# A change to a kernel

A Trainium2 kernel in raw Bass. Each change is traced through the code before it is run; then its result is given, and at the end why.

## The inputs

From the reference program:

~~~python
D_MODEL = 1024
BATCH = 1
SEQ = 1024
DEPTH = 1
N_BRANCHES = 4
BRANCH_WIDTH = D_MODEL // 4
RMS_EPS = 1e-6
CONV_WIDTH = 4
GLA_HEADS = 4
GLA_DV = BRANCH_WIDTH // GLA_HEADS
GLA_DK = GLA_DV // 2
GLA_RANK = 16
GLA_GATE_NORM = 16.0
GLA_CHUNK = 64
GLA_QK_W = GLA_HEADS * GLA_DK
GLA_V_W = GLA_HEADS * GLA_DV
LRU_WIDTH = BRANCH_WIDTH
LRU_BLOCKS = 4
LRU_C = 8.0
DIFF_HEADS = 4
DIFF_DV = BRANCH_WIDTH // DIFF_HEADS
DIFF_DH = DIFF_DV // 2
DIFF_QK_W = DIFF_HEADS * 2 * DIFF_DH
DIFF_V_W = DIFF_HEADS * DIFF_DV
Q_BLOCK = 128
GDN_HEADS = 4
GDN_DK = BRANCH_WIDTH // GDN_HEADS
GDN_DV = BRANCH_WIDTH // GDN_HEADS
GDN_CHUNK = 64
GDN_QK_W = GDN_HEADS * GDN_DK
GDN_V_W = GDN_HEADS * GDN_DV
IN_SPLITS = (GLA_QK_W, GLA_QK_W, GLA_V_W, GLA_V_W, 2 * GLA_RANK,
             LRU_WIDTH, LRU_WIDTH,
             DIFF_QK_W, DIFF_QK_W, DIFF_V_W,
             2 * GDN_QK_W + GDN_V_W, GDN_V_W, 4 * GDN_HEADS)
D_IN = sum(IN_SPLITS)
MEM_LEN = 256
XATTN_HEADS = 4
TOP_K = 2
~~~

The reference program's inputs, by name, type and shape:

~~~text
x: float32 [1, 1024, 1024]
mem: float32 [1, 256, 1024]
mix_norm: float32 [1, 1024]
w_in: float32 [1, 1024, 3120]
gla_lr_up: float32 [1, 2, 16, 128]
gla_lr_bias: float32 [1, 2, 128]
gla_norm: float32 [1, 64]
lru_conv_w: float32 [1, 4, 256]
lru_conv_b: float32 [1, 256]
lru_w_a: float32 [1, 2, 4, 64, 64]
lru_b_a: float32 [1, 2, 256]
lru_w_x: float32 [1, 2, 4, 64, 64]
lru_b_x: float32 [1, 2, 256]
lru_lambda: float32 [1, 2, 256]
diff_lq1: float32 [1, 32]
diff_lk1: float32 [1, 32]
diff_lq2: float32 [1, 32]
diff_lk2: float32 [1, 32]
diff_norm: float32 [1, 64]
gdn_conv_w: float32 [1, 4, 768]
gdn_a_log: float32 [1, 2, 4]
gdn_dt_bias: float32 [1, 2, 4]
gdn_norm: float32 [1, 64]
merge_w: float32 [1, 4, 1024, 1024]
merge_b: float32 [1, 4, 1024]
branch_up: float32 [1, 4, 256, 1024]
mix_out: float32 [1, 1024, 1024]
xattn_norm: float32 [1, 1024]
mem_norm: float32 [1, 1024]
xattn_wq: float32 [1, 1024, 1024]
xattn_wkv: float32 [1, 1024, 2048]
xattn_wo: float32 [1, 1024, 1024]
moe_norm: float32 [1, 1024]
moe_w_group: float32 [1, 1024, 4]
moe_b_group: float32 [1, 4]
moe_w_expert: float32 [1, 1024, 32]
moe_b_expert: float32 [1, 32]
moe_w1: float32 [1, 32, 1024, 512]
moe_w3: float32 [1, 32, 1024, 512]
moe_w2: float32 [1, 32, 512, 1024]
final_norm: float32 [1024]
~~~

## The kernel

This version passes the check below. Parts that the changes do not touch are left out, as marked.

~~~python
import math
from contextlib import ExitStack
import concourse.bass as bass
from concourse import mybir
P = 128
T = 1024
D = 1024
KT = D // P
TT = T // P
NH = 4
WS = 256.0
GSCALE = 1 / 16
# ... lines 13 to 18 left out
NE = 32
# ... lines 20 to 23 left out
NOV = (2 * T - 1) // P
# ... lines 25 to 29 left out
U32 = mybir.dt.uint32
# ... lines 31 to 57 left out
        self.sem, self.name, self.n, self.known, self.found = sem, name, 0, known, {}
    def mark(self, *key):
        self.n += 1
        assert key not in self.found, (self.name, key)
        self.found[key] = self.n
        return self.sem, 1
    def at(self, *key):
        if self.known is None:
            return self.sem, 1
        return self.sem, self.known[self.name][key]
    def last(self):
        return self.sem, self.n
def plan_panels(A):
# ... lines 71 to 79 left out
    def tm(name):
# ... lines 81 to 132 left out
def plan_schedule(panels):
    order = []
    at = [0]
    index = {p["name"]: i for i, p in enumerate(panels)}
# ... lines 137 to 161 left out
        for step in between:
# ... lines 163 to 197 left out
    gdn = [("fin", "diff")] + [None] * 8 + [("gdn_scal",)] + [None] * 2 + [("fin_tr", "diff")] + [None] * 2 + [("gdn_gam",)] + [None] * 2 + [("gdn_rows",)] + [None] * 2
    gdn += [("gdn_conv", "nq")] + [None] * 8 + [("gdn_silu", "nq")] + [None] * 3 + [("gdn_ss", "nq")] + [None] * 5
    gdn += [("gdn_conv", "nk"), ("gdn_norm", "nq")] + [None] * 8 + [("gdn_silu", "nk")] + [None] * 3 + [("gdn_ss", "nk")] + [None] * 5
    gdn += [("gdn_norm", "nk"), ("gdn_conv", "nv"), None, ("gdn_tm", "nk")] + [None] * 7
    gdn += [("gdn_silu", "nv"), ("gdn_first",)] + [None] * 2 + [("gdn_tm", "nv"), None]
# ... lines 203 to 218 stand in the diff
    again = [x for tt in range(TT) for x in (None, ("x_again", tt))]
    dense(*merge(3), between=[("fin", "gdn"), ("fin_gate", "gdn")] + [None] * 11 + [("early_in",), ("fin_tr", "gdn"), ("mem_again",)]
# ... lines 221 to 225 left out
    for tt in range(TT):
        late += [("norm_tile", "x1", tt)] + [None] * 3
    late += [None] * (64 + 32 + 18 - late.count(None))
    last = 2 * NH - 1
# ... lines 230 to 242 left out
def build(nc, A, out, known):
# ... lines 244 to 254 left out
    with ExitStack() as ctx:
        def sem(name):
            return ctx.enter_context(nc.semaphore(name))
        def counter(name):
            if name not in counters:
                counters[name] = Counter(sem(name), name, known)
            return counters[name]
        SB = ctx.enter_context(nc.sbuf_tensor("arena", [P, 52992], F32))
        PS = ctx.enter_context(nc.psum_tensor("psum", [P, 8, 512], F32))
        def f32(off, *shape):
            n = 1
            for s in shape:
                n *= s
            v = SB[:, off:off + n]
            if len(shape) == 2:
                v = v.rearrange("p (a b) -> p a b", b=shape[1])
            if len(shape) == 3:
                v = v.rearrange("p (a b c) -> p a b c", b=shape[1], c=shape[2])
            return v
# ... lines 274 to 283 left out
        at = [0]
# ... lines 285 to 304 left out
        BR = take(0)
# ... lines 306 to 335 left out
        LXP = SB[:, o:o + 2056].rearrange("p (a b) -> p a b", b=1028)
        LU = f32(o + 2056, 2, T)
        LG_ = f32(o + 4104, 2, T)
# ... lines 339 to 341 left out
        GQK = f32(BR, 2, T)
# ... lines 343 to 357 left out
        DQT = (f16(BR, 2, T), f16(BR + 1024, 2, T))
        DKT = (f16(BR + 2048, 2, T), f16(BR + 3072, 2, T))
# ... lines 360 to 380 left out
        UN = BR + 11776
        LQ_OFF = (UN, YP_OFF + 2048)
        LQ = [f32(o, 2048) for o in LQ_OFF]
        NLT = [[f32(o + 1024 * d, NH, P) for d in range(2)] for o in LQ_OFF]
# ... lines 385 to 391 stand in the diff
        XZC = [f32(BR + 10752 + 512 * s, 16, 32) for s in range(2)]
        INV_OFF = (BR + 8192, BR + 2048)
        NU = [f32(o, 32, 32) for o in INV_OFF]
        NUT = [f32(o + 1024, 32, 32) for o in INV_OFF]
        RAW = [SB[:, o:o + 2056].rearrange("p (a b) -> p a b", b=1028) for o in (UN, BR + 8184)]
        RAW_OF = {"nq": RAW[0], "nk": RAW[1], "nv": RAW[0]}
        NVF = f32(UN + 2056, 2, T)
        NSQ = f32(UN + 4104, 2, T)
        NZT = f32(BR + 2048, TT, 256)
        NTMP = f32(UN + 2048, TT, 256)
        assert UN + 7680 <= 52992, UN
# ... lines 403 to 412 left out
        GAS = n_gas.rearrange("p (d c h) -> p d c h", d=2, c=TT)
        GROWS = n_tmp.rearrange("p (k n) -> p k n", k=2)[0:64]
        BES = n_bes.rearrange("p (d c h) -> p d c h", d=2, c=TT)
# ... lines 416 to 442 left out
        SLOT = f32(o + 480, 2, TT)
        SLOTU = f32(o + 496, 2 * TT).bitcast(U32)
        IDX = f32(o + 512, NBLK).bitcast(U32)
# ... lines 446 to 452 stand in the diff
        XT2 = [tuple(f16(BR + 16384 + 1024 * s + 512 * q, KT, P) for q in range(2)) for s in range(2)]
        XN = [f32(H_OFF + 16384 + 1024 * tt, D) for tt in range(TT)]
# ... lines 455 to 468 left out
        r_gm, r_gs, r_m1, r_m2, r_x, r_ex, r_wm = (f32(o + 224 + 8 * j, TT) for j in range(7))
# ... lines 470 to 482 left out
        def bc(ap, *shape):
            return ap.broadcast_to(list(shape))
# ... lines 485 to 520 left out
        stack_in = [sem(f"diff_stack_in{h}") for h in range(NH)]
# ... lines 522 to 544 left out
        gates = [n for n, k in enumerate(kind_of) if k[0] == "gate" and n not in kept]
# ... lines 546 to 554 left out
        early = [n for n in gates if kind_of[n][1] == 3 and kind_of[n][2] in EARLY]
        def early_gate(kind):
            return f32(BR + 4096 * kind[3] + 512 * kind[2], 512)
        gate_out = [sem(f"early_gate_out{s}") for s in range(2)]
        gate_in = sem("early_gates_in")
        par_in = sem("params_in")
        N_PAR = 4
        x_in = [sem(f"x_in{tt}") for tt in range(TT)]
        x_again = sem("x_again")
        mem_in = sem("mem_in")
        gain_in = sem("gain_in")
        GAINS = ["x", "mem", "x1", "x2"]
        lq_out = [sem(f"gdn_lq_out{s}") for s in range(2)]
        lq_in = [sem(f"gdn_lq_in{s}") for s in range(2)]
        rows_out = sem("gdn_rows_out")
        gam_in = [sem(f"gdn_gam_in{s}") for s in range(2)]
        eg_in = sem("gdn_eg_in")
        diag_out = [sem(f"gdn_diag_out{b}") for b in range(2)]
        diag_in = [sem(f"gdn_diag_in{b}") for b in range(2)]
        inv_out = [sem(f"gdn_inv_out{b}") for b in range(2)]
        xhat_out = [sem(f"xhat_out{tt}") for tt in range(TT)]
        wr_in = sem("router_w_in")
        LAST_MM = len(kind_of) - 1
        w_in = [[sem(f"w{n}_in{half}") for half in range(2)] for n in (1, 3, 2)]
        w_hi = [sem(f"w{n}_hi") for n in (1, 3, 2)]
        w_lo = [sem(f"w{n}_lo") for n in (1, 3, 2)]
        rows_in = [sem(f"rows_in{s}") for s in range(2)]
        y_out = [sem(f"y_out{s}") for s in range(2)]
        pe_xt, pe_a1, pe_a3, pe_gt, pe_y = (sem(f"expert_pe_{n}") for n in ("xt", "a1", "a3", "gt", "y"))
        pe_used = (pe_a1, pe_a3, pe_y)
        act_sl, act_xt, act_gt, act_y = (sem(f"expert_act_{n}") for n in ("silu", "xt", "gt", "y"))
        vec_g, vec_xt, vec_gt = (sem(f"expert_vec_{n}") for n in ("g", "xt", "gt"))
        y_in = [sem(f"y_in{tt}") for tt in range(TT)]
        out_done = sem("out_done")
        spare_rows = sem("spare_rows")
        low_again = sem("low_rows_again")
        low_in = [sem(f"low_rows_in{tt}") for tt in range(TT)]
        def after(eng, semaphore, value):
            if not (isinstance(value, int) and value <= 0):
                eng.wait_ge(semaphore, value)
# ... lines 595 to 619 left out
        def make_lo(e, m, half):
            nc.vector.wait_ge(w_hi[m], 2 * e + half + 1)
            hi, lo = pieces(e, m)
            nc.vector.scalar_tensor_tensor(half_of(lo, half), half_of(XLAND[m], half), WS, half_of(hi, half),
                                           ALU.mult, ALU.subtract).then_inc(w_lo[m], 1)
        def beyond(eng, body):
            number = eng.value_load(OVI[0:1, 16:17], min_val=0, max_val=NOV)
# ... lines 627 to 633 stand in the diff
                what = step[0]
                if what == "mm":
# ... lines 636 to 652 left out
                    of = len(items) if kind[0] == "up" else len(items) // 4
# ... lines 654 to 767 left out
                elif what == "diff_qk":
                    u = step[1]
                    h, qt = divmod(u, TT)
# ... lines 771 to 794 left out
                elif what == "diff_pv":
                    u = step[1]
                    h, qt = divmod(u, TT)
# ... lines 798 to 1071 left out
            def block_beyond(e, j):
# ... lines 1073 to 1080 left out
        def _(sp):
            for step in schedule:
# ... lines 1083 to 1101 left out
                elif step[0] == "diff_stack":
# ... lines 1103 to 1109 left out
                    for m in range(2):
                        rows_of = slice(64 * (h % 2) + 32 * m, 64 * (h % 2) + 32 * m + 32)
                        for j in range(4):
                            to = slice(32 * j, 32 * j + 32)
                            sp.dma_start(KSTACK[h % 2][to, m, :], DKT[j % 2][rows_of, h // 2, :]).then_inc(stack_in[h], 16)
                            sp.dma_start(QSTACK[h % 2][to, m, :], DQT[j // 2][rows_of, h // 2, :]).then_inc(stack_in[h], 16)
                elif step[0] == "early_in":
                    sp.wait_ge(*counter("vec_fin").at("done", "gdn"))
# ... lines 1118 to 1121 left out
                elif step[0] == "x_again":
                    tt = step[1]
                    if tt == 0:
                        sp.wait_ge(*counter("pe_fin").at("tr", "gdn", 1))
# ... lines 1126 to 1145 left out
            sp.dma_start(gain_row, A["gains"][4].partition_broadcast(P)).then_inc(gain_in, 16)
            def load(e, m, done):
                for half in range(2):
                    sp.wait_ge(w_lo[m], 2 * done - 1 + half)
                    sp.dma_start(half_of(XLAND[m], half).unsqueeze(1), WSRC[m][:, bass.ds(e, 1), half * (KT, KT, KE)[m] // 2:(half + 1) * (KT, KT, KE)[m] // 2])\
                        .then_inc(w_in[m][half], 16)
            def ahead(e, s, n):
                for m in range(2):
                    if not (isinstance(e, int) and e >= NE - 2):
                        load(e + 2, m, e + 2)
# ... lines 1156 to 1168 stand in the diff
                sp.dma_start(out[tt * P:tt * P + P, :], XH_OUT[tt]).then_inc(out_done, 16)
            sp.wait_ge(out_done, 16 * TT)
        landed, n_land = {}, [0] * NLAND
        for i, p in enumerate(panels):
# ... lines 1173 to 1177 left out
        def _(act):
            S = nc.scalar
            for step in schedule:
# ... lines 1181 to 1190 left out
                elif what == "evac":
# ... lines 1192 to 1199 left out
                    if n in kept:
                        if n == kept[0]:
                            act.wait_ge(*counter("vec_gdn").at("state", TT - 1, 1))
                        S.activation(early_gate(kind), bank, ACT.Tanh, scale=0.5 / WS,
                                     bias=half_b[:, 8 * kind[1] + kind[2]:8 * kind[1] + kind[2] + 1]).then_inc(*e.mark(n))
                    elif name == "gate":
# ... lines 1206 to 1208 left out
                        elif gate_no[n] >= 2:
                            act.wait_ge(*counter("vec_evac").at(up_of(gates[gate_no[n] - 2])))
# ... lines 1211 to 1243 left out
                    elif name != "up":
# ... lines 1245 to 1251 left out
                        elif name in ("lx", "nq", "nk", "nv"):
                            base = LXP if name == "lx" else RAW_OF[name]
                            dst, src = base[:, kind[1], 2 + kind[2] * 512:2 + kind[2] * 512 + 512], bank
                        else:
                            base = {"lg": LG_, "gqk": GQK, "dq": DQT[0], "dk": DKT[0]}[name]
# ... lines 1257 to 1478 left out
                elif what == "diff_pv":
                    u = step[1]
                    h, qt = divmod(u, TT)
# ... lines 1482 to 1497 left out
                elif what == "gdn_ss":
                    s = step[1]
                    a, v, q = counter("act_gdnp"), counter("vec_gdnp"), counter("pe_gdn")
                    if s != "nv":
# ... lines 1502 to 1508 left out
                        S.activation(NSQ, NSQ, ACT.Exp, scale=-0.5, bias=lneighth if s == "nq" else 0.0).then_inc(*a.mark("rn", s))
                elif what == "gdn_tm":
                    s = step[1]
                    a, v, q = counter("act_gdnp"), counter("vec_gdnp"), counter("pe_gdn")
                    if s != "nq":
                        for j in range(4):
                            act.wait_ge(*q.at("tm", s, j))
                            S.activation((NKT if s == "nk" else NVT)[:, 2 * j:2 * j + 2, :],
                                         PS[:, 2 + j, :].rearrange("p (c n) -> p c n", c=2), ACT.Copy).then_inc(*a.mark("tm", s, j))
                elif what == "gdn_scal":
# ... lines 1519 to 1524 left out
                    S.activation(n_t[1], n_t[1], ACT.Exp).then_inc(*a.mark("e"))
                    S.activation(n_al, rows[:, R_ALOG:R_ALOG + 8], ACT.Exp).then_inc(*a.mark("al"))
                elif what == "gdn_gam":
                    a, v = counter("act_gdnp"), counter("vec_gdnp")
                    act.wait_ge(*counter("pe_gdn").at("gam"))
                    S.activation(n_eg, PS[:, 6, 0:192], ACT.Exp).then_inc(*a.mark("eg"))
                elif what == "gdn_rows":
                    a = counter("act_gdnp")
                    act.wait_ge(*counter("pe_gdn").at("rows"))
                    S.activation(GROWS[:, 0, :], PS[0:64, 6, 256:384], ACT.Copy).then_inc(*a.mark("rows"))
                    S.activation(GROWS[:, 1, :], PS[0:64, 6, 256:384], ACT.Exp).then_inc(*a.mark("egrows"))
                    act.wait_ge(*a.at("egrows"))
                    S.dma_start(A["gdn_rows"].rearrange("k r n -> r k n"), GROWS).then_inc(rows_out, 16)
                elif what == "gdn_first":
# ... lines 1539 to 1564 stand in the diff
                            for b in range(4):
                                bp = slice(32 * b, 32 * b + 32)
                                u0 = 16 * d + 4 * ((i ^ d) % 4)
                                S.activation(GDIAG[i // 4][bp, u0:u0 + 4, :], NLT[i % 2][d][bp, :, bp], ACT.Copy)\
                                    .then_inc(*a.mark("diag", i, d, b))
                elif what == "gdn_c":
                    i, part = step[1:]
                    a, v, q = (counter(f"{e}_gdn") for e in ("act", "vec", "pe"))
                    for d in range(2):
                        c = i if d == 0 else TT - 1 - i
                        if part == 0:
# ... lines 1576 to 1579 left out
                            for u in range(2):
                                r0 = 32 * d + 4 * c + 2 * u
                                S.dma_start(NQD[d][64 * u:64 * u + 64], A["gdn_rows"][1, r0:r0 + 2].partition_broadcast(64)).then_inc(eg_in, 16)
                        elif part in (2, 3):
                            rows_y, cols_y = OFF[d]
                            if part == 2:
                                act.wait_ge(*q.at("y", i, d, 6))
                                S.activation(NY[d][rows_y, :, cols_y], PS[rows_y, 2 + 3 * d, :].rearrange("p (h n) -> p h n", h=NH)[:, :, cols_y],
                                             ACT.Copy, scale=-1.0).then_inc(*a.mark("yn", i, d, 6))
                            else:
                                act.wait_ge(*q.at("zy", i, d, 6))
                                S.activation(NZ_[d][cols_y, :, rows_y], PS[cols_y, 4 + 3 * d, :].rearrange("p (h n) -> p h n", h=NH)[:, :, rows_y],
# ... lines 1592 to 1597 left out
                            act.wait_ge(*q.at("o", i, d))
                            S.activation(NO[:, c, :], PS[:, 2 + 3 * d, 0:256], ACT.Copy).then_inc(*a.mark("o", i, d))
                elif what == "gdn_out":
                    i = step[1]
                    act.wait_ge(*counter("vec_gdn").at("qt", i, 1))
                    for d in range(2):
                        S.dma_start(A["gdn_lq"][i ^ d, :, 1024 * d:1024 * d + 1024], LQ[i % 2][:, 1024 * d:1024 * d + 1024]).then_inc(lq_out[i % 2], 16)
                elif what == "gdn_ship":
                    b = step[1]
                    act.wait_ge(*counter("act_gdn").at("diag", 4 * b + 3, 1, 3))
                    S.dma_start(A["gdn_diag"][b].rearrange("u (p c) -> p u c", c=32), GDIAG[b]).then_inc(diag_out[b], 16)
                elif what == "gdn_read":
# ... lines 1610 to 1614 left out
                    else:
                        act.wait_ge(*counter("act_gdn").at("dt", 1, 1))
                    for d, m in enumerate((NUT[b], NU[b])):
                        S.dma_start(m[64 * d:64 * d + 64].rearrange("p r c -> p (r c)"),
# ... lines 1619 to 1625 stand in the diff
                                        m[64 * d:64 * d + 64].rearrange("p r c -> p (r c)")).then_inc(inv_out[b], 16)
                elif what == "gdn_load":
# ... lines 1628 to 1631 left out
                    if i < 2:
                        act.wait_ge(*counter("act_gdn").at("diag", TT - 2 + i, 1, 3))
# ... lines 1634 to 1636 left out
                elif what == "gdn_load_inv":
# ... lines 1638 to 1643 left out
                    for n in range(2):
                        S.dma_start(XZC[s][:, 8 * n:8 * n + 8, :],
                                    A["gdn_inv"][b, n, 8 * k:8 * k + 8].rearrange("u (p c) -> p u c", c=32)).then_inc(lq_in[s], 16)
                elif what == "merged_pair":
# ... lines 1648 to 1654 left out
                    if (k, h) == (KT - 1, 1):
                        act.wait_ge(*counter("vec_evac").at(g_of["up", 3, KT - 1, 1]))
                        S.dma_start(gain_row, A["gains"][1].partition_broadcast(P)).then_inc(gain_in, 16)
# ... lines 1658 to 1741 left out
            def block_beyond(e, j):
# ... lines 1743 to 1746 left out
                silu(e)
                g_copy(e)
# ... lines 1749 to 1755 stand in the diff
                for tt in range(t0, t1):
                    act.wait_ge(*v.at("sum", tt))
# ... lines 1758 to 1761 left out
                S.activation(f_r[:, t0:t1], f_r[:, t0:t1], ACT.Exp, scale=-0.5).then_inc(*a.mark("r", t0))
        @block.vector
        def _(dve):
# ... lines 1765 to 1784 left out
            for step in schedule:
# ... lines 1786 to 1946 left out
                    V.tensor_tensor(l_s, l_s, l_q, ALU.add).then_inc(*v.mark("sp"))
# ... lines 1948 to 1998 left out
                    V.scalar_tensor_tensor(TA, TA, 0.0, TB, ALU.max, ALU.add).then_inc(*v.mark("sp", d))
# ... lines 2000 to 2021 left out
                    V.scalar_tensor_tensor(QT_, GQK[:, 0, :], 32 ** -0.5, TB, ALU.mult, ALU.mult).then_inc(*v.mark("qt", d))
# ... lines 2023 to 2100 left out
                elif what == "diff_qk":
                    u = step[1]
                    h, qt = divmod(u, TT)
# ... lines 2104 to 2165 left out
                elif what == "gdn_scal":
# ... lines 2167 to 2172 left out
                    for d in range(2):
                        V.tensor_tensor(t3[0][:, d], ba[:, 1, d], bc(dtb[:, d].unsqueeze(1), P, TT, NH), ALU.add).then_inc(*v.mark("a", d))
# ... lines 2175 to 2180 left out
                    V.scalar_tensor_tensor(n_t[0], n_t[0], 0.0, n_la, ALU.max, ALU.add).then_inc(*v.mark("sp"))
# ... lines 2182 to 2186 left out
                elif what == "gdn_gam":
                    v, a = counter("vec_gdnp"), counter("act_gdnp")
                    dve.wait_ge(*a.at("eg"))
                    for by_slot, by_head in ((n_gas, PS[:, 6, 0:64]), (n_bes, n_beta)):
                        for u in range(2):
                            V.tensor_copy(by_slot.rearrange("p (a u t) -> p a u t", u=2, t=2)[:, :, u, :],
                                          by_head.rearrange("p (a t u) -> p a t u", t=2, u=2)[:, :, :, u])\
                                .then_inc(*v.mark("slots" if by_slot is n_bes else "gam", u))
# ... lines 2195 to 2199 left out
                elif what == "gdn_a":
# ... lines 2201 to 2203 left out
                    for d in range(2):
                        if part == 1:
                            dve.wait_ge(*a.at("dt", i, d))
# ... lines 2207 to 2222 stand in the diff
                    if first_row == 1:
                        dve.wait_ge(diag_in[b], 32)
                        V.tensor_copy(U[0:64], UT[0:64].rearrange("p r c -> p c r")).then_inc(*v.mark("forward", b))
                        dve.wait_ge(*v.last())
                    for j in range(first_row, next_row):
                        n = 31 - j
                        part = n_tmp[:, 0:n * j].rearrange("p (r c) -> p r c", c=j)
                        V.tensor_tensor(part, bc(U[:, j + 1:32, j:j + 1], P, n, j), bc(U[:, j:j + 1, 0:j], P, n, j), ALU.mult)\
                            .then_inc(*v.mark("term", b, j))
                        dve.wait_ge(*v.last())
                        V.tensor_tensor(U[:, j + 1:32, 0:j], U[:, j + 1:32, 0:j], part, ALU.subtract).then_inc(*v.mark("row", b, j))
                        dve.wait_ge(*v.last())
                    if next_row == 31:
                        V.tensor_scalar(UT, U.rearrange("p r c -> p c r"), -1.0, None, ALU.mult).then_inc(*v.mark("turned", b))
                        dve.wait_ge(*v.last())
                        V.tensor_scalar(U, U, -1.0, None, ALU.mult).then_inc(*v.mark("negative", b))
                        dve.wait_ge(*v.last())
                        for m in (U, UT):
                            V.memset(m.rearrange("p r c -> p (r c)")[:, ::33], 1.0).then_inc(*v.mark(*(("inv", b) if m is UT else ("one", b))))
                elif what == "gdn_c":
                    i, part = step[1:]
                    v, a, q, po = (counter(f"{e}_gdn") for e in ("vec", "act", "pe", "pool"))
                    for d in range(2):
# ... lines 2246 to 2252 left out
                        elif part == 1:
                            dve.wait_ge(*q.at("zy", i, d, 5))
                            rows_y, cols_y = OFF32[d][d]
                            V.tensor_copy(NX[d][rows_y, :, cols_y], B1[rows_y, :, cols_y]).then_inc(*v.mark("x", i, d, 5))
                            for b, (rows_y, cols_y) in enumerate(OFF32[d]):
                                V.tensor_copy(NZ_[d][cols_y, :, rows_y], B2[cols_y, :, rows_y]).then_inc(*v.mark("z" if b else "z0", i, d, 5))
# ... lines 2259 to 2327 left out
            def then(instruction, *key):
                instruction.then_inc(*v.mark(*key))
                dve.wait_ge(*v.last())
# ... lines 2331 to 2333 left out
                then(V.tensor_tensor(dst, w, bc(r_wm.unsqueeze(2), P, TT, n), ALU.is_equal), *key, "one")
# ... lines 2335 to 2370 left out
            then(V.tensor_copy(IDX[:, 0:NE], PS[:, 6, 300:300 + NE]), "index")
# ... lines 2372 to 2374 left out
            def slots():
                then(V.tensor_copy(r_cnt, PS[:, 7, TT * NE:TT * NE + NE]), "count")
                then(V.tensor_scalar(r_nov, r_cnt, float(P), None, ALU.is_gt), "beyond", 1)
                for m in range(2, T // P):
                    then(V.scalar_tensor_tensor(r_nov, r_cnt, float(m * P), r_nov, ALU.is_gt, ALU.add), "beyond", m)
# ... lines 2380 to 2394 left out
                then(V.tensor_scalar(t_row, t_row, -float(P * (NE - 1)), None, ALU.add), "slot_row0")
            def gates():
                slots = SLOT.rearrange("p k t -> p (k t)")
# ... lines 2398 to 2403 left out
                then(V.tensor_tensor(r_cmp, bc(K_J.unsqueeze(2), P, 16, NE), bc(r_inc.unsqueeze(1), P, 16, NE), ALU.is_ge), "ends")
                then(V.tensor_reduce(r_ov[:, 0:16], r_cmp, AX.X, ALU.add), "owners")
                then(V.tensor_copy(r_ov[:, 16:17], r_inc[:, NE - 1:NE]), "number")
                then(V.tensor_copy(OVI, r_ov), "owners_int")
            def rows_beyond():
                then(V.tensor_tensor(T_ROW, bc(K_ROW.unsqueeze(1), P, 2 * TT, P), bc(t_row.unsqueeze(2), P, 2 * TT, P), ALU.is_equal),
                     "slot_row_one")
                then(V.tensor_tensor(t_blk, t_ge[:, :, 0:NOV], t_ge[:, :, 1:NOV + 1], ALU.subtract), "slot_block_one")
# ... lines 2412 to 2424 stand in the diff
                then(V.tensor_tensor(r_gs, r_gs, swapped, ALU.mult), "low_of_0")
                then(V.tensor_tensor(r_gm, r_gm, swapped, ALU.mult), "high_of_1")
                then(V.tensor_tensor(GATE[:, 0, :], GATE[:, 0, :], r_gs, ALU.add), "gate_low")
                then(V.tensor_tensor(GATE[:, 1, :], GATE[:, 1, :], r_gm, ALU.add), "gate_high")
            def index_beyond():
                sorted_slots()
                dve.wait_ge(*q.at("table_beyond"))
                then(V.tensor_copy(IDX[:, NE:NBLK], PS[:, 7, 300:300 + NOV]), "gates")
# ... lines 2433 to 2437 left out
            def x_copy(e, s):
                for half in range(2):
                    dve.wait_ge(act_xt, 2 * e + 1 + half)
                    ks = slice(4 * half, 4 * half + 4)
                    V.tensor_tensor(XT[s][1][:, ks, :], PS[:, half, :].rearrange("p (k n) -> p k n", k=4), XT[s][0][:, ks, :],
                                    ALU.subtract).then_inc(vec_xt, 1)
            def g_copy(e):
                dve.wait_ge(act_gt, e + 1)
                V.tensor_tensor(GUT[1], PS[:, 4, :].rearrange("p (k n) -> p k n", k=KE), GUT[0], ALU.subtract).then_inc(vec_gt, 1)
            def period(e, s, n):
                more = not known_to_be(e, NE - 1)
                if more:
# ... lines 2450 to 2455 stand in the diff
                g_mul(e)
                if more:
# ... lines 2458 to 2471 left out
            def block_beyond(e, j):
                for m in range(3):
                    make_lo(e, m, 0)
                    make_lo(e, m, 1)
                x_copy(e, 0)
# ... lines 2477 to 2483 stand in the diff
                    dve.wait_ge(y_in[tt], 16)
                    V.scalar_tensor_tensor(X[:, tt, :], YG[1][:, tt, :], GATE[:, 1, tt:tt + 1], YG[0][:, tt, :], ALU.mult, ALU.add)\
# ... lines 2486 to 2492 left out
            for tt in range(TT):
                dve.wait_ge(low_in[tt], 16)
# ... lines 2495 to 2503 left out
        def _(pool):
# ... lines 2505 to 2537 left out
            for step in schedule:
# ... lines 2539 to 2555 left out
                elif what == "lru_dir":
                    d, t = step[1:]
                    po = counter("pool_lru")
                    if d + t == 0:
                        pool.wait_ge(*c.at("zero_row"))
                        pool.wait_ge(*counter("vec_norm").at("x", "lo", TT - 1))
                        G.dma_start(YROWS[NE * P:, :].rearrange("(b p) d -> p b d", p=P),
                                    bc(ZERO_ROW.unsqueeze(1), P, NOV, D)).then_inc(spare_rows, 16)
# ... lines 2564 to 2571 left out
                elif what == "diff_pre":
# ... lines 2573 to 2575 left out
                    G.iota(DWH.bitcast(I32), pattern=[[-1, 1920]], base=896, channel_multiplier=1).then_inc(*po.mark("iota"))
# ... lines 2577 to 2590 left out
                elif what == "gdn_a":
# ... lines 2592 to 2594 left out
                    if part == 0:
                        for d in range(2):
# ... lines 2597 to 2632 stand in the diff
                    po, v, q = (counter(f"{e}_gdn") for e in ("pool", "vec", "pe"))
                    def spread(dst, of, d):
                        src = XZC[s][:, 8 * of + 4 * d:8 * of + 4 * d + 4, :]
                        return G.tensor_tensor(dst.rearrange("p h (b c) -> p h b c", b=4), bc(src.unsqueeze(2), P, NH, 4, 32),
                                               bc(blk_of.unsqueeze(1).unsqueeze(3), P, NH, 4, 32), ALU.mult)
                    if part == 0:
                        for d in range(2):
# ... lines 2640 to 2642 left out
                            spread(NX[d], d, d).then_inc(*po.mark("x", i, d))
                            spread(NZ_[d], 1 - d, d).then_inc(*po.mark("z", i, d))
                    elif part == 1:
                        for d in range(2):
                            c_ = i if d == 0 else TT - 1 - i
# ... lines 2648 to 2654 left out
                            G.tensor_tensor(NKD[d].rearrange("p t (u n) -> p (t u) n", u=2), k4, heads(EG[:, 1, d, c_, :]), ALU.mult)\
                                .then_inc(*po.mark("kd", i, d))
                elif what == "experts_first":
                    po = counter("pool_route")
                    pool.wait_ge(*counter("vec_merge").at(g_of["up", 3, KT - 1, 1]))
                    for o_, n, b_, ch in ((0, 32, 32, 0), (32, 32, 0, 0), (64, 16, 0, 0)):
                        G.iota(K_INT[:, o_:o_ + n], pattern=[[-1 if b_ else 1, n]], base=b_, channel_multiplier=ch)\
                            .then_inc(*po.mark("iota", o_))
                    G.iota(K_INT[:, 80:88], pattern=[[P, TT]], base=0, channel_multiplier=1).then_inc(*po.mark("iota_tok"))
                    G.iota(K2_INT[:, 0:NBLK + 1], pattern=[[P, NBLK + 1]], base=0, channel_multiplier=0).then_inc(*po.mark("iota_blk"))
                    G.iota(K2_INT[:, NBLK + 1:NBLK + 1 + P], pattern=[[1, P]], base=0, channel_multiplier=0).then_inc(*po.mark("iota"))
            v = counter("vec_route")
            for tt in range(TT):
                pool.wait_ge(xhat_out[tt], 16)
            pool.wait_ge(*v.at("index"))
# ... lines 2670 to 2677 stand in the diff
                pool.wait_ge(w_lo[m], 2 * NE)
                pool.wait_ge(w_hi[m], 2 * NE)
# ... lines 2680 to 2685 stand in the diff
                    with pool.If(number > j):
                        G.indirect_dma_start(XR[0], None, XH_D, bass.IndirectOffsetOnAxis(IDX[:, NE + j:NE + j + 1], 0)).then_inc(rows_in[0], 16)
# ... lines 2688 to 2729 left out
def kernel(**inputs):
# ... lines 2731 to 2740 left out
    def program(known):
        nc = _bacc.Bacc("TRN2", target_bir_lowering=False, num_devices=1)
        A = {n[3:-5]: nc.dram_tensor(n, v.shape, mybir.dt.from_np(v.dtype), kind="ExternalInput").ap()
             for n, v in arrays.items()}
        out = nc.dram_tensor("out_0_dram", (1, T, D), F32, kind="ExternalOutput").ap()
        A["gdn_lq"] = nc.dram_tensor("gdn_lq", (TT, P, 2048), F32, kind="Internal").ap()
        A["early_gates"] = nc.dram_tensor("early_gates", (2 * len(EARLY), P, 512), F32, kind="Internal").ap()
        A["gdn_rows"] = nc.dram_tensor("gdn_rows", (2, 64, P), F32, kind="Internal").ap()
        A["gdn_diag"] = nc.dram_tensor("gdn_diag", (2, 32, 4096), F32, kind="Internal").ap()
        A["gdn_inv"] = nc.dram_tensor("gdn_inv", (2, 2, 32, 4096), F32, kind="Internal").ap()
        A["xhat"] = nc.dram_tensor("xhat", (T, D), F32, kind="Internal").ap()
        A["yrows"] = nc.dram_tensor("yrows", (NBLK * P, D), F32, kind="Internal").ap()
# ... lines 2753 to 2756 left out
~~~

## The check

Each version is built for the chip and then run in the instruction-level simulator with its race detector on. The run must end, and the outputs must be finite and agree with the reference within bounds. A version can fail by a data race, a semaphore race, a deadlock, NaN or inf, wrong values, a read of memory that it has not written, or a refusal by the build. The simulator fills memory that was never written with NaN and refuses most reads of bytes that still belong to an earlier tile.

## Change 1, to the kernel above

~~~diff
--- before.py
+++ after.py
@@ -203,16 +203,20 @@
     inv = lambda b, p: [("gdn_inv", b, 3 * p + 1, 3 * p + 4)]
     gdn += [("gdn_a", 0, 0), None, None, None, None]
     for i in range(TT):
-        gdn += [("gdn_a", i, 1)] + {6: inv(0, 0), 7: inv(0, 2)}.get(i, []) + [None] + [("gdn_a", i + 1, 0), None] * (i + 1 < TT)
-        gdn += [("gdn_a", i, 2), ("gdn_out", i)] + {3: [("gdn_ship", 0)], 6: inv(0, 1), 7: [("gdn_ship", 1), None]}.get(i, []) + [None]
-        gdn += [("gdn_read", 0), None] * (i == 4) + [None] * (i >= 6)
-    for p in range(3, 10):
-        gdn += inv(0, p) + [None] * (2 + (p > 3)) + [("gdn_load", p - 7)] * (p in (7, 8)) + [("gdn_read", 1), ("gdn_inv", 1, 1, 31)] * (p == 4)
-    gdn += [("gdn_back", 0)] + [None] * 5 + [("gdn_load_inv", 0), ("gdn_load_inv", 1)] + [None] * 5
+        gdn += [("gdn_a", i, 1), None] + [("gdn_a", i + 1, 0), None] * (i + 1 < TT) + [("gdn_a", i, 2), ("gdn_out", i)]
+        gdn += {3: [("gdn_ship", 0)], 5: inv(0, 0), 6: inv(0, 1), 7: [("gdn_ship", 1)]}.get(i, []) + [None]
+        gdn += {4: [("gdn_read", 0)], 7: [None]}.get(i, [])
+    for p in range(2, 10):
+        gdn += inv(0, p) + [None] * 2 + {5: [("gdn_read", 1)], 6: [("gdn_load", 0)], 7: [("gdn_load", 1)]}.get(p, [])
+    gdn += [("gdn_back", 0)]
+    for p in range(6):
+        gdn += inv(1, p) + [None, None] + [("gdn_load_inv", 0), ("gdn_load_inv", 1)] * (p == 2)
     for i in range(TT):
         for part in range(7):
-            gdn += [("gdn_back", 1)] * ((i, part) == (0, 3))
-            gdn += [("gdn_c", i, part), None]
+            gdn += [("gdn_back", 1)] * ((i, part) == (0, 6))
+            gdn += [("gdn_c", i, part), None] + [None] * (i < 2 and part in (1, 4))
+            if i == 0 and part in (1, 2, 4, 5):
+                gdn += inv(1, 6 + (1, 2, 4, 5).index(part))
             if part == 2 and i and i + 1 < TT:
                 gdn += [("gdn_load", i + 1), ("gdn_load_inv", i + 1)]
     dense("nq", "nk", "nv", *merge(2), *[f"early{q}" for q in (1, 2)], "nz", between=gdn)
@@ -385,7 +389,9 @@
         NQT = [[f32(o + 1024 * d + 512, NH, P) for d in range(2)] for o in LQ_OFF]
         NX, NY, NZ_ = ([f32(UN + 2048 + 1536 * d + 512 * j, NH, P) for d in range(2)] for j in range(3))
         NKE, NKD, NWK, NQD, NVN = ([f32(UN + 5120 + 1280 * d + 256 * j, 2, P) for d in range(2)] for j in range(5))
-        NGR = [[f32(BR + 8192 + 1024 * j + 512 * d, NH, P) for d in range(2)] if j < 2 else (NX, NZ_)[j % 2] for j in range(TT)]
+        NGR = [f32(BR + 8192 + 1024 * j, 2, 512) if j < 2 else f32(UN + 2048, 2, 1536)[:, :, 512 * (j % 3):512 * (j % 3) + 512]
+               for j in range(TT)]
+        NDT = [[m[:, d, :].rearrange("p (h n) -> p h n", h=NH) for d in range(2)] for m in NGR]
         CH = [c for k in range(TT // 2) for c in (k, TT - 1 - k)]
         AT = [CH.index(i) for i in range(TT)]
         GDIAG = [f32(UN + 5120 + 1024 * b, 32, 32) for b in range(2)]
@@ -446,7 +452,7 @@
         OVI = f32(o + 561, 17).bitcast(I32)
         f_ss, f_r = f32(o + 580, TT), f32(o + 588, TT)
         SLOT_SORTED, swapped = f32(o + 580, 2, TT), SLOT[:, 1, :]
-        SLOT_EARLY = f32(o + 580, TT).bitcast(U32)
+        SLOT_EARLY = f32(o + 952, TT).bitcast(U32)
         K2_INT = f32(o + 600, NBLK + 1 + P).bitcast(I32)
         K2_F = f32(o + 776, NBLK + 1 + P)
         K_BLK, K_ROW = K2_F[:, 0:NBLK + 1], K2_F[:, NBLK + 1:NBLK + 1 + P]
@@ -627,7 +633,11 @@
             with eng.Fori(0, NOV) as j:
                 with eng.If(number > j):
                     body(j + NE, j)
-            return number
+        def beyond_in_line(eng, body):
+            number = eng.value_load(OVI[0:1, 16:17], min_val=0, max_val=NOV)
+            for j in range(NOV):
+                with eng.If(number > j):
+                    body(j + NE, j)
         @block.tensor
         def _(pe):
             for step in schedule:
@@ -1156,13 +1166,13 @@
                 if not (known_to_be(e, 0) or known_to_be(e, NE - 1)):
                     load(e + 1, 2, e + 1)
             def load_beyond(e, j):
+                for tt in range(TT):
+                    sp.wait_ge(low_in[tt], 16)
                 expert = sp.value_load(OVI[0:1, bass.ds(j, 1)], min_val=0, max_val=NE - 1)
                 for m in range(3):
                     load(expert, m, e)
             experts(sp, lambda: [load(1, m, 1) for m in range(3)], ahead, lambda: None)
             sp.wait_ge(*counter("vec_route").at("gates"))
-            for tt in range(TT):
-                sp.wait_ge(low_in[tt], 16)
             beyond(sp, load_beyond)
             for tt in range(TT):
                 sp.wait_ge(*counter("vec_final").at("out", tt))
@@ -1539,26 +1549,22 @@
                     act.wait_ge(*counter("vec_gdnp").at("conv", "nk", 1))
                     act.wait_ge(rows_out, 16)
                     for j in range(2):
-                        for d in range(2):
-                            r0 = 32 * d + 4 * CH[j]
-                            S.dma_start(NGR[j][d], A["gdn_rows"][0, r0:r0 + 4].partition_broadcast(P)).then_inc(gam_in[j], 16)
+                        S.dma_start(NGR[j], A["gdn_rows"][0].rearrange("(d c h) n -> c d (h n)", d=2, h=NH)[CH[j]].partition_broadcast(P))\
+                            .then_inc(gam_in[j], 16)
                 elif what == "gdn_a":
                     i, part = step[1:]
                     a, v, q, po = (counter(f"{e}_gdn") for e in ("act", "vec", "pe", "pool"))
                     if part == 0:
+                        for j in (2, 3) if i == 0 else (i + 3,) if i + 3 < TT else ():
+                            if j < 5:
+                                act.wait_ge(*counter("act_gdnp").at("tm", "nv", 3))
+                            else:
+                                act.wait_ge(*v.at("qt", j - 3, 1))
+                            S.dma_start(NGR[j], A["gdn_rows"][0].rearrange("(d c h) n -> c d (h n)", d=2, h=NH)[CH[j]].partition_broadcast(P))\
+                                .then_inc(gam_in[j % 2], 16)
                         for d in range(2):
                             act.wait_ge(*po.at("low", i, d))
-                            if i:
-                                act.wait_ge(*v.at("qt", i - 1, d))
-                            else:
-                                act.wait_ge(*counter("act_gdnp").at("tm", "nv", 3))
-                            S.activation(NY[d], NGR[i][d], ACT.Exp).then_inc(*a.mark("dt", i, d))
-                        j = i + 2
-                        for d in range(2):
-                            if j < TT:
-                                act.wait_ge(*(a.at("dt", j - 2, d) if j >= 4 else counter("act_gdnp").at("tm", "nv", 3)))
-                                r0 = 32 * d + 4 * CH[j]
-                                S.dma_start(NGR[j][d], A["gdn_rows"][0, r0:r0 + 4].partition_broadcast(P)).then_inc(gam_in[j % 2], 16)
+                            S.activation(NDT[i][d], NDT[i][d], ACT.Exp).then_inc(*a.mark("dt", i, d))
                     elif part == 2:
                         for d in range(2):
                             act.wait_ge(*v.at("lt", i, d))
@@ -1619,7 +1625,7 @@
                                     A["gdn_diag"][b, 16 * d:16 * d + 16].rearrange("u (b f) -> (u b) f", b=4)).then_inc(diag_in[b], 16)
                 elif what == "gdn_back":
                     b = step[1]
-                    act.wait_ge(*counter("pool_gdn" if b else "vec_gdn").at("inv", b))
+                    act.wait_ge(*counter("vec_gdn").at("inv", b))
                     for n, m in enumerate((NU[b], NUT[b])):
                         for d in range(2):
                             S.dma_start(A["gdn_inv"][b, n].rearrange("(k e h) (b f) -> e k (h b) f", e=2, h=NH, b=4)[d],
@@ -1749,7 +1755,7 @@
                 y_copy(e, 0, j + NE // 2)
             experts(act, lambda: x_copy(0, 0), period, lambda: y_copy(NE - 1, 1, NE // 2 - 1))
             act.wait_ge(*v.at("gates"))
-            beyond(act, block_beyond)
+            beyond_in_line(act, block_beyond)
             a, v = counter("act_final"), counter("vec_final")
             S.preload_act_table_set(LN_EXP)
             for t0, t1 in BATCHES:
@@ -2207,16 +2213,16 @@
                             if i >= 2:
                                 dve.wait_ge(*a.at("diag", i - 2, d, 3))
                                 dve.wait_ge(lq_out[s], 32 * (i // 2))
-                            V.tensor_tensor(NLT[s][d], NY[d], bc(BES[:, d, CH[i], :].unsqueeze(2), P, NH, P), ALU.mult)\
+                            V.tensor_tensor(NLT[s][d], NDT[i][d], bc(BES[:, d, CH[i], :].unsqueeze(2), P, NH, P), ALU.mult)\
                                 .then_inc(*v.mark("dt1", i, d))
                             dve.wait_ge(*v.last())
                             BB = PS[:, 3 + 3 * s:5 + 3 * s, :]
                             for u in range(2):
                                 dve.wait_ge(*q.at("qk", i, u))
-                            for n, (of, to, by) in enumerate((("lt", NLT[s][d], NLT[s][d]), ("qt", NQT[s][d], NY[d]))):
+                            for n, (of, to, by) in enumerate((("lt", NLT[s][d], NLT[s][d]), ("qt", NQT[s][d], NDT[i][d]))):
                                 to, by = (m.rearrange("p (u t) n -> p u (t n)", u=2) for m in (to, by))
                                 V.tensor_tensor(to, BB[:, :, 256 * n:256 * n + 256], by, ALU.mult).then_inc(*v.mark(of, i, d))
-                elif what == "gdn_inv" and not step[1]:
+                elif what == "gdn_inv":
                     b, first_row, next_row = step[1:]
                     v = counter("vec_gdn")
                     U, UT = NU[b], NUT[b]
@@ -2412,13 +2418,14 @@
                 for k in range(2):
                     blk = t_blk[:, k * TT:k * TT + TT, :]
                     then(V.tensor_tensor(blk, blk, bc(K_TOK.unsqueeze(2), P, TT, NOV), ALU.mult), "table_beyond" if k else "table_beyond0")
+            def early_slots():
+                then(V.tensor_tensor(SLOT_SORTED[:, 0, :], SLOT[:, 0, :], SLOT[:, 1, :], ALU.min), "slot_low")
+                then(V.tensor_scalar(r_x, SLOT_SORTED[:, 0, :], float(P * (NE - 1) - 1), None, ALU.min), "slot_early")
+                then(V.tensor_copy(SLOT_EARLY, r_x), "slots_early_int")
             def sorted_slots():
-                then(V.tensor_tensor(SLOT_SORTED[:, 0, :], SLOT[:, 0, :], SLOT[:, 1, :], ALU.min), "slot_low")
                 then(V.tensor_tensor(SLOT_SORTED[:, 1, :], SLOT[:, 0, :], SLOT[:, 1, :], ALU.max), "slot_high")
                 then(V.tensor_copy(SLOTU, SLOT_SORTED.rearrange("p k t -> p (k t)")), "slots_int")
                 then(V.tensor_tensor(swapped, SLOT[:, 0, :], SLOT[:, 1, :], ALU.is_gt), "swapped")
-                then(V.tensor_scalar(SLOT[:, 0, :], SLOT_SORTED[:, 0, :], float(P * (NE - 1) - 1), None, ALU.min), "slot_early")
-                then(V.tensor_copy(SLOT_EARLY, SLOT[:, 0, :]), "slots_early_int")
                 then(V.tensor_tensor(GATE[:, 0, :], r_gm, swapped, ALU.mult), "low_of_1")
                 then(V.tensor_tensor(GATE[:, 1, :], r_gs, swapped, ALU.mult), "high_of_0")
                 then(V.tensor_scalar(swapped, swapped, -1.0, 1.0, ALU.mult, ALU.add), "not_swapped")
@@ -2450,6 +2457,7 @@
                     make_lo(e + 1, 0, 0)
                     make_lo(e + 1, 0, 1)
                 if known_to_be(e, NE - 2):
+                    early_slots()
                     gates()
                 if known_to_be(e, NE - 1):
                     rows_beyond()
@@ -2477,7 +2485,7 @@
                 g_mul(e)
                 g_copy(e)
             experts(dve, first_rows, period, index_beyond)
-            beyond(dve, block_beyond)
+            beyond_in_line(dve, block_beyond)
             v, a = counter("vec_final"), counter("act_final")
             def sums(t0, t1):
                 for tt in range(t0, t1):
@@ -2597,36 +2605,12 @@
                             c_ = CH[i]
                             if i == 0:
                                 pool.wait_ge(*counter("vec_gdnp").at("gam", 1))
-                            pool.wait_ge(gam_in[i % 2], 32 * (i // 2) + 32)
-                            G.tensor_tensor(NGR[i][d], NGR[i][d], bc(GAS[:, d, c_, :].unsqueeze(2), P, NH, P), ALU.subtract)\
+                            pool.wait_ge(gam_in[i % 2], 16 * (i // 2) + 16)
+                            G.tensor_tensor(NDT[i][d], NDT[i][d], bc(GAS[:, d, c_, :].unsqueeze(2), P, NH, P), ALU.subtract)\
                                 .then_inc(*po.mark("diff", i, d))
                             pool.wait_ge(*po.last())
-                            G.affine_select(out=NGR[i][d], in_=NGR[i][d], compare_op=ALU.is_ge, fill=-10000.0, base=0,
+                            G.affine_select(out=NDT[i][d], in_=NDT[i][d], compare_op=ALU.is_ge, fill=-10000.0, base=0,
                                             pattern=[[0, NH], [-1 if d else 1, P]], channel_multiplier=1 if d else -1).then_inc(*po.mark("low", i, d))
-                elif what == "gdn_inv" and step[1]:
-                    b, first_row, next_row = step[1:]
-                    po = counter("pool_gdn")
-                    U, UT = NU[b], NUT[b]
-                    if first_row == 1:
-                        pool.wait_ge(diag_in[b], 32)
-                        pool.wait_ge(*counter("act_gdn").at("dt", TT - 1, 1))
-                        G.tensor_copy(U[0:64], UT[0:64].rearrange("p r c -> p c r")).then_inc(*po.mark("forward", b))
-                        pool.wait_ge(*po.last())
-                    for j in range(first_row, next_row):
-                        n = 31 - j
-                        part = NX[0].rearrange("p h n -> p (h n)")[:, 0:n * j].rearrange("p (r c) -> p r c", c=j)
-                        G.tensor_tensor(part, bc(U[:, j + 1:32, j:j + 1], P, n, j), bc(U[:, j:j + 1, 0:j], P, n, j), ALU.mult)\
-                            .then_inc(*po.mark("term", b, j))
-                        pool.wait_ge(*po.last())
-                        G.tensor_tensor(U[:, j + 1:32, 0:j], U[:, j + 1:32, 0:j], part, ALU.subtract).then_inc(*po.mark("row", b, j))
-                        pool.wait_ge(*po.last())
-                    if next_row == 31:
-                        G.tensor_scalar(UT, U.rearrange("p r c -> p c r"), -1.0, None, ALU.mult).then_inc(*po.mark("turned", b))
-                        pool.wait_ge(*po.last())
-                        G.tensor_scalar(U, U, -1.0, None, ALU.mult).then_inc(*po.mark("negative", b))
-                        pool.wait_ge(*po.last())
-                        for m in (U, UT):
-                            G.memset(m.rearrange("p r c -> p (r c)")[:, ::33], 1.0).then_inc(*po.mark(*(("inv", b) if m is UT else ("one", b))))
                 elif what == "gdn_c":
                     i, part = step[1:]
                     s = i % 2
@@ -2670,8 +2654,7 @@
             for e in range(NE):
                 after(pool, pe_xt, 2 * (e - 1))
                 G.indirect_dma_start(XR[e % 2], None, XH_D, bass.IndirectOffsetOnAxis(IDX[:, e:e + 1], 0)).then_inc(rows_in[e % 2], 16)
-            pool.wait_ge(*v.at("gates"))
-            number = pool.value_load(OVI[0:1, 16:17], min_val=0, max_val=NOV)
+            pool.wait_ge(*v.at("slots_early_int"))
             pool.wait_ge(y_out[1], 16 * (NE // 2 - 1))
             pool.wait_ge(y_out[0], 16 * NE // 2)
             for m in range(2):
@@ -2680,6 +2663,8 @@
             for tt in range(TT):
                 G.indirect_dma_start(YG[0][:, tt, :], None, YROWS[0:P * (NE - 1), :], bass.IndirectOffsetOnAxis(SLOT_EARLY[:, tt:tt + 1], 0))\
                     .then_inc(low_in[tt], 16)
+            pool.wait_ge(*v.at("gates"))
+            number = pool.value_load(OVI[0:1, 16:17], min_val=0, max_val=NOV)
             pool.wait_ge(y_out[1], 16 * NE // 2)
             with pool.If(number > 0):
                 for j in range(NOV):
~~~

### Trace

1. The diff in order:
 - Schedule: `gdn_inv` for b=1 is spread over the steps after `gdn_back` 0 and inside the first `gdn_c`; `gdn_read`, `gdn_load`, `gdn_load_inv` and `gdn_back` 1 move.
 - `NGR` becomes one [128, 2, 512] view per j, with three rotating slots for j>=2. `NDT` is its per-direction view.
 - `SLOT_EARLY` moves from o+580 to o+952.
 - `beyond_in_line` unrolls over NOV for act and dve.
 - The SP `low_in` waits move inside `load_beyond`.
 - `gdn_first` issues one DMA per j on `gam_in[j]`. `gdn_a` part 0 issues loads further ahead on `gam_in[j % 2]`, and the exp works in place.
 - `gdn_back` 1 waits on `vec_gdn`. The vector reads `NDT` instead of `NY` and runs both inverses. The pool inverse is removed.
 - `early_slots` splits off from `sorted_slots`, and the pool gathers low rows before its `gates` wait.

2. Inverse rows. `inv(b, p)` covers 3p+1 to 3p+3. For b=0: p=0 at i=5, p=1 at i=6, then 2 to 9, ending at row 30 with next_row 31. For b=1: p=0 to 5 after `gdn_back` 0, then 6, 7, 8, 9 at parts 1, 2, 4, 5 of i=0. `gdn_back` 1 comes at part 6, after them. `gdn_read` 1 comes at p=5 of b=0, ahead of the vector's wait on `diag_in[1]`. No cycle appears, and the marks stay unique because each (b, j) occurs once.

3. Inverse 0 memory. `NU[0]` and `NUT[0]` cover BR+8192 to BR+10239, the same bytes as `NGR[0]` and `NGR[1]`. The exp result now stays in `NGR[1]`, which the vector reads until `qt(1, 1)`, while the printed wait before the read names `dt(1, 1)`. Does `gdn_read` 0 overwrite early? It stands after i=4 on the act queue. At `gdn_a(2, 0)` act has already waited on `v.at("qt", 2, 1)` for j=5, and that mark follows `qt(1, 1)` on the vector. The suspicion closes with that wait.

4. Rotating slots. j % 3 for j=2 to 7 gives 2, 0, 1, 2, 0, 1. So j=5 reuses the slot of 2, 6 that of 3, 7 that of 4. The line `act.wait_ge(*v.at("qt", j - 3, 1))` names exactly the last reader of the old content: the vector does `qt` for d=0 and then d=1. j=2, 3, 4 take slots that previously held NVF and similar data, guarded by `tm nv 3`. The widths are 2*1536, UN+2048 to UN+5120, within NX/NY/NZ_. The slots are sound.

5. DMA shapes. `A["gdn_rows"][0]` is (64, 128); "(d c h) n -> c d (h n)" with d=2, h=4 gives c=8, then [2, 512] per chunk, broadcast to 128 partitions. It matches `NGR[j]`. One DMA gives 16, and the pool's wait is `16 * (i // 2) + 16`, so totals agree: j=0 gives 16, j=2 gives 32, j=4 gives 48, j=6 gives 64 on `gam_in[0]`.

6. The totals agree, but can the wait for j=0 be met by other increments? `gdn_first` issues j=0 on `gam_in[0]` and j=1 on `gam_in[1]`. At `gdn_a(0, 0)` the act queue executes, for j in (2, 3):
 `act.wait_ge(*counter("act_gdnp").at("tm", "nv", 3))`
 then `S.dma_start(NGR[j], ...).then_inc(gam_in[j % 2], 16)`.
 This now stands before `act.wait_ge(*po.at("low", i, d))`. The mark `tm nv 3` is an act copy of a PE result of the nv branch; neither it nor its producer chain, as printed, waits on `gam_in`. So j=0 and j=2 may both be in flight on `gam_in[0]`, and j=1 and j=3 on `gam_in[1]`.

7. The removed code is the comparison. There j=2 was issued after act had waited on `po.at("low", 0, d)` for both d. The pool produces `low(0, 0)` only after `pool.wait_ge(gam_in[0], 32)`, so j=0 had landed. j=3 followed `low(1, *)` likewise. One j at a time was outstanding per semaphore. The new order loses that edge.

8. By hand for the first trip: pool waits `gam_in[0] >= 16`. A DMA's 16 is a count of per-engine increments arriving independently. j=0 may have contributed 10 and j=2 the other 6, and the wait passes with part of `NGR[0]` unlanded. Does the act queue order them? The Trainium skill's DMA page ("DMA: Bandwidth & Descriptors") says completion is not FIFO per issuing engine and that two DMAs in flight on one semaphore let such a wait pass early; it asks for one semaphore per in-flight slot. Same-queue issue does not close this.

9. Middle trip: `gdn_a(1, 0)` issues j=4 on `gam_in[0]`, with only `tm nv 3` as its own wait. Act has passed `low(0, *)`, so the 16 that Pool waits for has been counted, but nothing has waited for j=2. The pool's wait for i=2 is `gam_in[0] >= 32`, which j=2 and j=4 can jointly meet. At `gdn_a(2, 0)` j=5 waits on `qt(2, 1)`; the vector mark follows `dt(2, 1)`, but act itself issues `dt(2, *)` after this wait in the same step.

10. Step 9 exposes a second question: does act at `gdn_a(2, 0)` block for ever? In the branch i=2, j = i + 3 = 5 and the wait names `qt, j - 3 = 2`. `qt(2, 1)` is made by vector part 2 of i=2, which needs `dt1(2, d)`, which reads `NDT[2]`. Vector part 1 has `if part == 1: dve.wait_ge(*a.at("dt", i, d))`, so `qt(2, 1)` needs `dt(2, 1)`. Act marks `dt(2, 1)` only after the j loop in the same `gdn_a(2, 0)` step, on the same in-order queue. The schedule puts ("gdn_a", 2, 0) between parts 1 and 2 of i=1. Act waits for the vector, and the vector waits for act.

11. The index is checked again. The tuple is `(2, 3) if i == 0 else (i + 3,) if i + 3 < TT else ()`. i=1 gives j=4, which is below 5. i=2 gives j=5: `else: act.wait_ge(*v.at("qt", j - 3, 1))` is `qt(2, 1)`. The counter `v` is `vec_gdn`, the one the vector marks with `(of, i, d)`, `of` being "qt". No other mark makes a key `("qt", i, d)` in the lines printed. The dt marks follow the loop. The cycle is real on every schedule. Step 3's closure therefore rests on a wait that is never passed.

12. Remaining places. `K2_F` ends at o+776+48+128 = o+952, so `SLOT_EARLY` starts just past it; what follows is left out. `early_slots` fills `SLOT_EARLY` before the pool's wait on `slots_early_int`. `SLOT[:, 0]` is no longer overwritten before `swapped`. The repeated SP `low_in` waits are monotone.

13. Two faults remain. The shared `gam_in` increments are reachable first in time: j=2 is issued at `gdn_a(0, 0)`, long before act stops at `gdn_a(2, 0)`, and a race detector that checks waits against unordered increments meets it at the pool's first `gam_in[0]` wait. The cycle of step 10 is certain on every schedule, but is reached later, if the run gets that far. The forecast is a semaphore race reported first, with a hang as the alternative.

Verdict before the run: it fails with a semaphore race (chance of passing: 2 in 100).

### Result

The version failed with a semaphore race.

~~~text
SemaphoreRace: Activation (I-13038) increments semaphore 132:gdn_gam_in0 from 16 to 32 and is not ordered after Pool (I-19115)'s wait for it >= 16, which can be met by Activation (I-13021) (incremented it to 16) and also by this update: on hardware the wait may pass after either.
~~~

## Trying a fix

Steps 6 to 8 found it: Activation's I-13038 is the j=2 load raising `gdn_gam_in0` 16 to 32, I-13021 is j=0, and Pool's I-19115 waits for 16. Each load needs `low(j - 2, *)` first, which j = i + 2 after the exps supplies; that also removes step 10's cycle.

~~~diff
--- before.py
+++ after.py
@@ -1556,5 +1556,8 @@
                     a, v, q, po = (counter(f"{e}_gdn") for e in ("act", "vec", "pe", "pool"))
                     if part == 0:
-                        for j in (2, 3) if i == 0 else (i + 3,) if i + 3 < TT else ():
+                        for d in range(2):
+                            act.wait_ge(*po.at("low", i, d))
+                            S.activation(NDT[i][d], NDT[i][d], ACT.Exp).then_inc(*a.mark("dt", i, d))
+                        for j in (i + 2,) if i + 2 < TT else ():
                             if j < 5:
                                 act.wait_ge(*counter("act_gdnp").at("tm", "nv", 3))
@@ -1563,7 +1566,4 @@
                             S.dma_start(NGR[j], A["gdn_rows"][0].rearrange("(d c h) n -> c d (h n)", d=2, h=NH)[CH[j]].partition_broadcast(P))\
                                 .then_inc(gam_in[j % 2], 16)
-                        for d in range(2):
-                            act.wait_ge(*po.at("low", i, d))
-                            S.activation(NDT[i][d], NDT[i][d], ACT.Exp).then_inc(*a.mark("dt", i, d))
                     elif part == 2:
                         for d in range(2):
~~~

Act now passes `low(i, 0)` and `low(i, 1)`, both after Pool's waits for load i, before it issues load i + 2, so one load per semaphore is outstanding and the counts stay. For j=5 the wait names `qt(2, 1)`, which the vector makes in a step before `gdn_a(3, 0)`. No semaphore or space is added. The moved second inverse, `SLOT_EARLY` and the unrolled blocks rest partly on left-out lines and could hide another fault. Chance of passing: 72 in 100.

The patched version passed the check.

The run confirms the reordering; the patched version was not run on a chip. It cures the fault: Activation now waits for `low(i, d)` before load i + 2. It gives up the earlier steps that the change gave to loads 3 to 7: load j is issued in `gdn_a(j - 2, 0)` after the exps, as in the kernel before the change. Loads 3 and 4 no longer follow a wait for `qt(j - 3, d)`. The sentence "Each load needs `low(j - 2, *)` first" is too strict. Activation's own wait on `gam_in[j % 2]` for the earlier load's count would also order the loads, and a semaphore per slot in `gam_in` would cure the race without that order, since each of Pool's waits would then count only its own slot's loads. With either, the `qt` waits of loads 5 to 7 must still move behind the work that they wait for. No run reported step 10's cycle or tested another hunk alone.

## Why change 1 failed

The rule that decides the case comes from the message and from the Trainium skill's DMA page: DMAs in flight on one semaphore can fill each other's count, so Pool could read part of `NGR[0]` before it lands. In the kernel before the change, Activation's wait for `low(0, d)`, which Pool marks only after its own wait, stood between the two loads. A chip could meet this; the version was not run on one.

The trace in hindsight. The forecast was right, by the right cause, found in steps 6 to 8.

Step 10 is false in "made by vector part 2 of i=2": the `qt` lines stand under `if part == 1:`, after the `dt` wait. The cycle holds all the same, by the code: Activation waits for `qt(2, 1)` before issuing `dt(2, 1)`. The run did not report it, and the patched version lacks it: there j=5 is issued at `gdn_a(3, 0)`, after part 1 of i=2.

Step 3 rests on a wait that is never passed, as step 11 says; `gdn_out` 1 also waits for `qt(1, 1)` ahead of `gdn_read` 0 and closes the suspicion without it.

The `tm nv 3` guard in steps 4 and 6 and the bytes after `SLOT_EARLY` in step 12 rest on left-out lines. Step 12 is false in "no longer overwritten before `swapped`": in the kernel before the change, `slot_early` already wrote `SLOT[:, 0, :]` after `swapped`, so nothing was overwritten early there.

To carry over. When a DMA prefetch is moved ahead of the wait that used to precede it, check for each wait on its semaphore that an increment which the wait does not count is ordered after the wait, or after the increments that it counted. Loads that one wait counts together may be in flight together. Check too that the moved load's wait does not depend on work issued later on the same queue.
